# A change to a kernel

A Trainium2 kernel in Tile. Each change is traced through the code before it is run; then its result is given, and at the end why.

## The inputs

From the reference program:

~~~python
D_MODEL = 1024
BATCH = 1
SEQ = 256
DEPTH = 2
GRID_W = 64
CTX_LEN = 256
EPS = 1e-6
F32 = jnp.float32
MLA_HEADS = 8
MLA_NOPE = 64
MLA_ROPE = 32
MLA_V = 64
MLA_Q_LORA = 256
MLA_KV_LORA = 128
ROPE_NF = MLA_ROPE // 4
ROPE_BASE = 10000.0
Q_BLOCK = 128
HY_CH = 512
HY_ORDER = 2
HY_BANDS = 16
HY_EMB_DIM = 1 + 2 * HY_BANDS
HY_FILTER_WIDTH = 64
HY_SIN_FREQ = 1.0
HY_DECAY_TARGET = 1e-2
HY_FAST_DECAY = 0.3
HY_SLOW_DECAY = 1.5
HY_MIN_DECAY = math.log(HY_DECAY_TARGET) / HY_SLOW_DECAY
HY_MAX_DECAY = math.log(HY_DECAY_TARGET) / HY_FAST_DECAY
AB_IN = MLA_Q_LORA + MLA_KV_LORA + MLA_ROPE + (HY_ORDER + 1) * HY_CH
AB_OUT = MLA_HEADS * MLA_V + HY_CH
HG_EXPAND = 128
HG_HEADS = D_MODEL // HG_EXPAND
HG_WIDTH = HG_HEADS * HG_EXPAND
HG_CHUNK = 64
FFN_HIDDEN = 2816
N_EVEN = (DEPTH + 1) // 2
N_ODD = DEPTH // 2
kernel_name = 'hybrid_mla_hyena_hgrn2_prefix_dit'
~~~

The reference program's inputs, by name, type and shape:

~~~text
x: float32 [1, 256, 1024]
c: float32 [1, 1024]
ctx: float32 [1, 256, 1024]
c_ctx: float32 [1024]
mod_w: float32 [2, 1024, 6144]
mod_b: float32 [2, 6144]
norm1_g: float32 [2, 1024]
norm2_g: float32 [2, 1024]
ffn_w_up: float32 [2, 1024, 5632]
ffn_conv_w: float32 [2, 3, 5632]
ffn_conv_b: float32 [2, 5632]
ffn_w_down: float32 [2, 2816, 1024]
ab_w_in: float32 [1, 1024, 1952]
mla_q_norm_g: float32 [1, 256]
mla_w_q_b: float32 [1, 256, 768]
mla_kv_norm_g: float32 [1, 128]
mla_w_kv_b: float32 [1, 128, 1024]
hy_conv_w: float32 [1, 3, 1536]
hy_conv_b: float32 [1, 1536]
hy_w1: float32 [1, 33, 64]
hy_b1: float32 [1, 64]
hy_w2: float32 [1, 64, 64]
hy_b2: float32 [1, 64]
hy_w3: float32 [1, 64, 2048]
hy_bias: float32 [1, 2, 512]
ab_w_out: float32 [1, 1024, 1024]
hg_w_in: float32 [1, 1024, 5120]
hg_lb_logits: float32 [2, 2, 1024]
hg_norm_g: float32 [1, 128]
hg_w_out: float32 [1, 1024, 1024]
final_norm_g: float32 [1024]
~~~

## The kernel

This version passes the check below. Parts that the changes do not touch are left out, as marked.

~~~python
import math
from contextlib import ExitStack, contextmanager
import numpy as np
import concourse.bass as bass
import concourse.tile as tile
from concourse import mybir
F32 = mybir.dt.float32
F32R = mybir.dt.float32r
U8 = mybir.dt.uint8
AF = mybir.ActivationFunctionType
ALU = mybir.AluOpType
AX = mybir.AxisListType
PSUM = bass.MemoryType.PSUM
D = 1024
SEQ = 256
HID = 2816
NHB = HID // 128
EPS = 1e-6
def constants():
# ... lines 20 to 22 left out
    tp = np.arange(128)
# ... lines 24 to 37 left out
    lo, hi = math.log(1e-2) / 1.5, math.log(1e-2) / 0.3
# ... lines 39 to 41 left out
    rows = SEQ // 64
# ... lines 43 to 81 left out
GSB = 2
ENG = dict(pn=(0, 1, 0, 0), pt=(0, 0, 1, 0), q=1, kv=(1, 1), es=1, uh=0, po=1, pr=2, c1=0, zl=0, zh=2, hwh=1, hwl=2, am=(0, 0), sd=(0, 0), ov=1)
class Kern:
    def __init__(self, ctx, tc, A, out):
        self.tc, self.nc, self.A, self.out = tc, tc.nc, A, out
        self.ctx = ctx
        P = lambda name, bufs, **k: ctx.enter_context(tc.tile_pool(name=name, bufs=bufs, **k))
        self.const = P("const", 1)
        self.wp = P("wp", 1)
        self.RB, self.HB, self.hb = 2, 4, 4
        self.rawp, self.nraw = None, 0
        self.modb = "sc"
        self.tags, self.nmm = ["mm"], 0
    def pool(self, name, side="left"):
        return self.tc.tile_pool(name=name, bufs=1, side=side, reuse_waits="tile")
# ... lines 97 to 108 left out
    def cp(self, e, dst, src):
        return self.nc.scalar.copy(dst, src) if e == 1 else self.tt(e).tensor_copy(dst, src)
    def mul_s(self, e, dst, src, k):
        if e == 1:
            return self.nc.scalar.mul(dst, src, k)
        return self.tt(e).tensor_scalar(dst, src, k, None, op0=ALU.mult)
    def bank(self, tag):
        return self.ps.tile([128, 512], F32, tag=tag, bufs=self.nbank[tag], name=tag)
    def mmps(self):
        self.nmm += 1
        return self.bank(self.tags[self.nmm % len(self.tags)])
    def tpps(self):
        return self.bank("tp")
    def load_raw(self, W, kb0, nkb, c0, n):
        pool, bufs = self.wp, self.RB
        if self.rawp:
            self.nraw += 1
            if self.nraw % (self.RB + self.rawp[1]) >= self.RB:
                pool, bufs = self.rawp
        raw = pool.tile([128, 2048], F32, tag="raw", bufs=bufs, name="raw")
        v = raw[:, : nkb * n].rearrange("p (k n) -> p k n", k=nkb)
        dma = self.nc.sync.dma_start(
            out=v, in_=W[kb0 * 128 : (kb0 + nkb) * 128, c0 : c0 + n].rearrange("(k p) n -> p k n", p=128)
        )
        self.raw_dma = dma.ins
        return v
    def split_w(self, v, pool=None):
        nc = self.nc
        k, n = v.shape[1], v.shape[2]
        pool = pool or self.wp
        bufs = self.HB if pool is self.wp else self.hb
        hi = pool.tile([128, 1024], F32R, tag="hi", bufs=bufs, name="hi")
        lo = pool.tile([128, 1024], F32R, tag="lo", bufs=bufs, name="lo")
        hv = hi[:, : k * n].rearrange("p (k n) -> p k n", k=k)
        lv = lo[:, : k * n].rearrange("p (k n) -> p k n", k=k)
        nc.scalar.copy(hv, v)
        nc.vector.tensor_tensor(lv, v, hv.bitcast(F32), op=ALU.subtract)
        return hv, lv
    def mm3(self, ps, l, r, start, stop):
        mm = self.nc.tensor.matmul
        mm(ps, lhsT=l[0], rhs=r[0], start=start, stop=False)
        mm(ps, lhsT=l[0], rhs=r[1], start=False, stop=False)
        return mm(ps, lhsT=l[1], rhs=r[0], start=False, stop=stop)
# ... lines 152 to 157 left out
    def gemm_b(self, actf, kbs, tiles, W, wkb0, c0, n, evac, last=1, behind=()):
# ... lines 159 to 163 left out
        for g in groups:
            parts = []
            with self.after(behind if g is not groups[0] else ()):
                for c, m in g:
                    raw = self.load_raw(W, wkb0 + c, m, c0, n)
# ... lines 169 to 179 left out
    def setup(self):
        nc, A, const = self.nc, self.A, self.const
        ncol = sum(k for _, k in COLS)
        self.ones = const.tile([128, 128], F32R, name="ones")
        self.ident = const.tile([128, 128], F32, name="ident")
# ... lines 185 to 187 left out
        self.ah = const.tile([128, 8, 512], F32R, name="ah")
        self.al = const.tile([128, 8, 512], F32R, name="al")
# ... lines 190 to 196 left out
    def cv(self, name, i, n=1):
        o = OFF[name] + i
        return self.colt[:, o : o + n]
    def mod_chunk(self, layer, part, half):
        self.mod_finish(self.mod_row(layer, part, half), layer, part, half)
    def mod_row(self, layer, part, half):
        nc = self.nc
        c0 = part * D + half * 512
        ps = self.bank(self.modb)
        W = self.A["mod_w"][layer]
        ops = []
        for h in range(4):
            raw = self.modp.tile([128, 2, 512], F32, tag="mraw", bufs=self.MB, name="mraw")
            self.mod_dma = nc.sync.dma_start(out=raw, in_=W[h * 256 : h * 256 + 256, c0 : c0 + 512].rearrange("(k p) n -> p k n", p=128)).ins
            ops += [(self.cs[:, 2 * h + k, :], raw[:, k, :]) for k in range(2)]
        for n, (l, r) in enumerate(ops):
            j = n % 4
            pe = nc.tensor.matmul(ps[32 * j : 32 * j + 32, :], lhsT=l, rhs=r, start=(n < 4), stop=(n >= len(ops) - 4),
                                  tile_position=(0, 32 * j))
        self.mod_pe = pe.ins
        row = self.modp.tile([128, 512], F32, tag="modrow", bufs=1, name="modrow")
        nc.scalar.copy(row, ps)
        return row
    def mod_finish(self, row, layer, part, half):
        nc = self.nc
        pc = self.bank(self.modb)
        for b in range(4):
            pe = nc.tensor.transpose(pc[:, self.tok(b)], row[:, self.tok(b)], self.ident)
        self.mod_pe = pe.ins
        dst = self.modc[:, layer, part, half * 4 : half * 4 + 4, :]
        bias = self.cv("mod_b", layer * 48 + part * 8 + half * 4, 4).unsqueeze(2).broadcast_to((128, 4, 2))
        nc.vector.tensor_reduce(dst, pc.rearrange("p (b j r) -> p b r j", b=4, j=4)[:, :, 0:2, :], axis=AX.X, op=ALU.add)
        nc.vector.tensor_tensor(dst, dst, bias, op=ALU.add)
        if part in (1, 4):
            gname = "norm1_g" if part == 1 else "norm2_g"
            gc = self.cv(gname, layer * 8 + half * 4, 4).unsqueeze(2).broadcast_to((128, 4, 2))
            sc = self.scal[:, layer, part // 3, half * 4 : half * 4 + 4, :]
            nc.vector.scalar_tensor_tensor(sc, dst, 1.0, gc, op0=ALU.add, op1=ALU.mult)
    def mod_vec(self, layer, part, half, seqs):
        nc = self.nc
        c0 = part * D + half * 512
        W = self.A["mod_w"][layer]
        acc = [self.modp.tile([128, 512], F32, tag="macc", bufs=2, name="macc") for s in seqs]
        for h in range(4):
            raw = self.modp.tile([128, 2, 512], F32, tag="mraw", bufs=self.MB, name="mraw")
            nc.sync.dma_start(out=raw, in_=W[h * 256 : h * 256 + 256, c0 : c0 + 512].rearrange("(k p) n -> p k n", p=128))
            for k in range(2):
                for s in seqs:
                    c, w = self.cs[:, 2 * h + k, s : s + 1], raw[:, k, :]
                    if h == 0 and k == 0:
                        nc.vector.tensor_scalar(acc[s], w, c, None, op0=ALU.mult)
                    else:
                        nc.vector.scalar_tensor_tensor(acc[s], w, c, acc[s], op0=ALU.mult, op1=ALU.add)
        for s in seqs:
            pc = self.bank(self.modb)
            for b in range(4):
                nc.tensor.transpose(pc[:, self.tok(b)], acc[s][:, self.tok(b)], self.ident)
            dst = self.modc[:, layer, part, half * 4 : half * 4 + 4, s]
            nc.vector.tensor_reduce(dst, pc.rearrange("p (b r) -> p b r", b=4), axis=AX.X, op=ALU.add)
            nc.vector.tensor_tensor(dst, dst, self.cv("mod_b", layer * 48 + part * 8 + half * 4, 4), op=ALU.add)
            if part in (1, 4):
                gc = self.cv("norm1_g" if part == 1 else "norm2_g", layer * 8 + half * 4, 4)
                nc.vector.scalar_tensor_tensor(self.scal[:, layer, part // 3, half * 4 : half * 4 + 4, s], dst, 1.0, gc,
                                               op0=ALU.add, op1=ALU.mult)
    def gate_rows(self, pool, G, layer, part, seqs, parts=None, tag=("gdg", 1), e=2):
# ... lines 262 to 264 left out
        one = self.ident.unsqueeze(1).broadcast_to((128, 4, 128))
# ... lines 266 to 285 left out
        hi = pool.tile([128, 8, n], F32R, tag="ghi", bufs=1, name="ghi")
        lo = pool.tile([128, 8, n], F32R, tag="glo", bufs=1, name="glo")
        nc.vector.tensor_copy(hi, g)
        nc.vector.tensor_tensor(lo, g, hi.bitcast(F32), op=ALU.subtract)
# ... lines 290 to 311 left out
    def modulate(self, pool, xns, s, layer, which, kps=range(4)):
        nc = self.nc
        for kp in kps:
            tp = self.tpps()
# ... lines 316 to 321 left out
            for b in range(2):
                k = 2 * kp + b
                act = nc.scalar.activation(h[:, b, :], tp[:, b * 256 : b * 256 + 256], AF.Identity,
                                     scale=self.scal[:, layer, which, k, s : s + 1],
                                     bias=self.modc[:, layer, 3 * which, k, s : s + 1])
# ... lines 327 to 331 left out
    def tile_mod(self, pool, xn, t, layer, which, q):
        nc = self.nc
        tp = self.tpps()
# ... lines 335 to 337 left out
        for k in range(4):
            self.mod_act = nc.scalar.activation(h[:, k, :], tp[:, self.tok(k)], AF.Identity,
                                                scale=self.scal[:, layer, which, q + k, 0:1],
                                                bias=self.modc[:, layer, 3 * which, q + k, 0:1]).ins
        return h
    def tile_split(self, h, t, q):
        hi, lo = self.ah[:, q : q + 4, self.tok(t)], self.al[:, q : q + 4, self.tok(t)]
# ... lines 345 to 348 left out
    def after(self, anchors):
        with ExitStack() as st:
            for a in anchors:
                st.enter_context(self.tc.issue_after(a))
            yield
# ... lines 354 to 372 left out
    def conv3(self, y, ps, nseq, w, b):
        nc = self.nc
        nc.scalar.activation(y, ps, AF.Identity, scale=w[1], bias=b)
        yv = y.rearrange("p (s t) -> p s t", s=nseq)
        pv = ps.rearrange("p (s t) -> p s t", s=nseq)
        nc.vector.scalar_tensor_tensor(yv[:, :, 1:], pv[:, :, : SEQ - 1], w[0], yv[:, :, 1:], op0=ALU.mult, op1=ALU.add)
        nc.vector.scalar_tensor_tensor(yv[:, :, : SEQ - 1], pv[:, :, 1:], w[2], yv[:, :, : SEQ - 1], op0=ALU.mult, op1=ALU.add)
    def ffn_load(self, layer, b0):
        W = self.A["ffn_w_up"][layer]
# ... lines 382 to 389 left out
    def ffn(self, pool, gpool, layer, nseq, G, fillers, sss, first=None, behind=(), ahead={}):
        nc, A = self.nc, self.A
        ntok = nseq * 256
        tiles = list(range(2 * nseq))
# ... lines 394 to 399 left out
        for p0, p1 in parts:
            for b0 in range(p0, p1, 2):
# ... lines 402 to 404 left out
                for sp in range(spl):
                    for b in (b0, b0 + 1):
                        o = (b - b0) * 128
                        for kind, r in ((0, rg), (1, rv)):
                            if sp == 0:
                                if (b, kind) in ps:
                                    continue
                                if (b, kind) not in wt:
                                    with self.after(behind if b0 == 0 else ()):
                                        wt[b, kind] = self.split_w(r[:, :, o : o + 128])
                                ps[b, kind] = self.mmps()
                            h, l = wt[b, kind]
                            c = slice(sp * w, sp * w + w)
                            for k in range(8):
                                self.mm3(ps[b, kind][:, c], (h[:, k, :], l[:, k, :]),
                                         (self.ah[:, k, c], self.al[:, k, c]), k == 0, k == 7)
                        if sp == spl - 1:
                            ys = []
                            for kind in range(2):
                                y = pool.tile([128, ntok], F32, tag=f"y{kind}", bufs=2, name="y")
                                blk = kind * 22 + b
                                self.conv3(y, ps[b, kind][:, :ntok], nseq, [cw(0, blk), cw(1, blk), cw(2, blk)],
                                           self.cv("ffn_conv_b", layer * 44 + blk))
                                ys.append(y)
                            nc.scalar.activation(ys[0], ys[0], AF.Silu)
                            nc.gpsimd.tensor_tensor(ys[1], ys[0], ys[1], op=ALU.mult)
                            nc.scalar.copy(gh[:, b - p0, :], ys[1])
                            nc.vector.tensor_tensor(gl[:, b - p0, :], ys[1], gh[:, b - p0, :].bitcast(F32), op=ALU.subtract)
                if fillers:
                    fillers.pop(0)()
            gt = lambda kb, t: (gh[:, kb, t * 128 : t * 128 + 128], gl[:, kb, t * 128 : t * 128 + 128])
            mkres = self.resid(gpool, G, sss if p1 == NHB else None)
            for c in range(2):
                self.gemm_b(gt, list(range(p1 - p0)), tiles, Wd, p0, c * 512, 512, mkres(c),
                            last=2 if (c == 1 and p1 == NHB) else 1)
                if fillers:
                    fillers.pop(0)()
    def sin_reduced(self, pool, out, ps, bias):
        nc = self.nc
        n = ps.shape[1]
        C1, C2, C3 = 6.28125, 0.0019350051879882812, 3.019916e-07
# ... lines 446 to 448 left out
        nc.vector.tensor_scalar(a, ps, bias, None, op0=ALU.add)
        nc.vector.tensor_scalar(k, a, 1.0 / (2.0 * math.pi), MAGIC, op0=ALU.mult, op1=ALU.add)
        nc.vector.tensor_scalar(k, k, -MAGIC, None, op0=ALU.add)
        for c in (C1, C2, C3):
# ... lines 453 to 455 left out
    def spec_features(self, tmp):
        nc, A = self.nc, self.A
# ... lines 458 to 469 left out
        ps = self.tpps()
        nc.tensor.matmul(ps[:64, :256], lhsT=w1, rhs=z, start=True, stop=True)
        self.sin_reduced(tmp, a1, ps[:64, :256], b1)
        ps = self.tpps()
        nc.tensor.matmul(ps[:64, :256], lhsT=w2, rhs=a1, start=True, stop=True)
        self.sin_reduced(tmp, a2[:64, :], ps[:64, :256], b2)
        ps = self.tpps()
        for _ in range(5):
            nc.tensor.matmul(ps[:, :256], lhsT=self.cs[:, 0:4, :], rhs=self.cs[:, :, :], start=True, stop=True)
        nc.sync.dma_start(out=self.ident, in_=A["ident"])
        self.spec_in = (a2, w3)
    def spec_tables(self, sp, tmp):
        nc, A = self.nc, self.A
# ... lines 483 to 487 left out
    def spec_order(self, o, kp, tmp):
        nc, A = self.nc, self.A
# ... lines 490 to 493 left out
        for par in range(2):
            hf = tmp.tile([128, 512], F32, tag="hf", bufs=1, name="hf")
            hb = tmp.tile([128, 512], F32, tag="hb", bufs=1, name="hb")
            for d, h in ((0, hf), (1, hb)):
                pp = self.mmps()
# ... lines 499 to 503 left out
            p = tmp.tile([128, 512], F32, tag="hp", bufs=2, name="hp")
            m = tmp.tile([128, 512], F32, tag="hmn", bufs=2, name="hmn")
            nc.vector.tensor_tensor(p, hf, hb, op=ALU.add)
            nc.gpsimd.tensor_tensor(m, hf, hb, op=ALU.subtract)
            pm.append((p, m))
        for ri in range(2):
            E, O = self.mmps(), self.mmps()
            nc.tensor.matmul(E, lhsT=self.dft[:, ri, :], rhs=pm[0][ri], start=True, stop=True)
            nc.tensor.matmul(O, lhsT=self.dft[:, 2 + ri, :], rhs=pm[1][ri], start=True, stop=True)
            es = tmp.tile([128, 512], F32, tag="es", bufs=1, name="es")
            nc.scalar.copy(es, E)
            nc.vector.tensor_tensor(self.K[o][:, ri, :], es, O, op=ALU.add)
            nc.vector.tensor_tensor(self.K[o][:, 2 + ri, :], es, O, op=ALU.subtract)
    def long_conv(self, pool, src, s, o, hf, evac, dve=0):
        nc = self.nc
        tp = self.bank("cv")
        for par in range(2):
            for c in range(2):
                sv = src[:, 2 * hf + c, s * 256 : s * 256 + 256].rearrange("p (t two) -> p two t", two=2)[:, par, :]
                nc.tensor.transpose(tp[:, par * 256 + c * 128 : par * 256 + c * 128 + 128], sv, self.ident)
        uh = pool.tile([128, 512], F32R, tag="uh", bufs=1, name="uh")
# ... lines 525 to 530 stand in the diff
                self.mm3(P[:, ri * 256 : ri * 256 + 256], [d[:, b, :] for d in self.dftr], (uh[:, x], ul[:, x]), True, True)
        es = pool.tile([128, 512], F32, tag="uw", bufs=2, name="es")
        self.cp(ENG["es"], es, E)
        am = [pool.tile([128, 512], F32, tag=f"ua{x}", bufs=1, name="ua") for x in range(2)]
        nc.vector.tensor_tensor(am[0], es, O, op=ALU.add)
        nc.vector.tensor_tensor(am[1], es, O, op=ALU.subtract)
        K = self.K[o]
        sd = []
        for x in range(2):
            eng = nc.vector if x < dve else nc.gpsimd
            a = am[x]
            av = a.rearrange("p (r c) -> p r c", r=2)
            t = pool.tile([128, 512], F32, tag="uw", bufs=2, name="ut1")
            k0 = K[:, 2 * x : 2 * x + 2, hf * 256 : hf * 256 + 256]
            k1 = self.fap(K[:, 2 * x + 1, hf * 256 : hf * 256 + 1], 0, [[-512, 2], [1, 256]])
            eng.tensor_tensor(t.rearrange("p (r c) -> p r c", r=2), av, k0, op=ALU.mult)
            eng.tensor_tensor(av, av, k1, op=ALU.mult)
            eng.tensor_tensor(t[:, :256], t[:, :256], t[:, 256:], op=ALU.subtract)
            eng.tensor_tensor(t[:, 256:], a[:, :256], a[:, 256:], op=ALU.add)
# ... lines 550 to 555 stand in the diff
            for par in range(2):
                for ri in range(2):
# ... lines 558 to 563 stand in the diff
        nc = self.nc
        sh = pool.tile([96, 256], F32, tag="rsh", bufs=1, name="rsh")[64:96, :]
        nc.vector.stream_shuffle(sh, v, [i ^ 8 for i in range(32)])
        nc.vector.tensor_tensor(sh, sh, self.rope_t[64:96, 1, :], op=ALU.mult)
        nc.vector.tensor_tensor(v, v, self.rope_t[64:96, 0, :], op=ALU.mult)
        nc.vector.tensor_tensor(v, v, sh, op=ALU.add)
    def tok(self, t):
        return slice(t * 128, t * 128 + 128)
    def mla_z(self, pool, behind):
        nc, A = self.nc, self.A
# ... lines 574 to 576 left out
        def evac(t, ps):
            z = pool.tile([128, 416], F32, tag="zq", bufs=4, name="zq")
            nc.vector.tensor_copy(z, ps[:, :416])
            nc.scalar.activation(sq, z[:, :256], AF.Square, accum_out=ss[:, t : t + 1])
            nc.scalar.activation(sq[:, :128], z[:, 256:384], AF.Square, accum_out=ss[:, 4 + t : 5 + t])
            zq[t] = z
        self.gemm_b(self.act_t, list(range(8)), [0, 1, 2, 3], A["ab_w_in"][0], 0, 0, 416, evac, behind=behind)
        self.zq, self.mss = zq, ss
    def mla_first(self, mp, pool):
        nc, A = self.nc, self.A
# ... lines 587 to 594 left out
        for b in range(3):
            tp = self.tpps()
            for t in range(4):
                nc.tensor.transpose(tp[:, self.tok(t)], zq[t][:, b * 128 : b * 128 + 128], self.ident)
            tmp = pool.tile([128, 512], F32, tag="ztmp", bufs=1, name="ztmp")
            g = self.cv("mla_q_norm_g", b) if b < 2 else self.cv("mla_kv_norm_g", 0)
            nc.scalar.mul(tmp, tp, g)
            nc.vector.tensor_copy(self.zh[:, b, :], tmp)
            nc.vector.tensor_tensor(self.zl[:, b, :], tmp, self.zh[:, b, :].bitcast(F32), op=ALU.subtract)
        tp = self.tpps()
        for t in range(4):
            nc.tensor.transpose(tp[:96, self.tok(t)], zq[t][:, 320:416], self.ident)
        self.kt = [mp.tile([96, 512], F32, name=f"kt{i}") for i in range(3)]
        kr = self.kt[0][64:96, :]
        nc.scalar.copy(kr, tp[64:96, :])
        self.rope(pool, kr[:, 0:256])
        for i in (1, 2):
            nc.scalar.copy(self.kt[i][64:96, :], kr)
        r = self.load_raw(A["mla_w_kv_b"][0], 0, 1, 0, 1024)
        kvh, kvl = self.split_w(r)
        ov = self.const.tile([128, 2, 4, 512], F32, tag="xo", bufs=1, name="ov")
        self.v, self.o = ov[:, 0], ov[:, 1]
        vw = lambda w: w[:, 0, :].rearrange("p (h c) -> p h c", h=8)[:, :, 64:128]
        for t in range(4):
            ps = self.mmps()
            self.mm3(ps.rearrange("p (h c) -> p h c", h=8), (self.zh[:, 2, self.tok(t)], self.zl[:, 2, self.tok(t)]),
                     (vw(kvh), vw(kvl)), True, True)
            self.cp(ENG["ov"], self.v[:, t, :], ps)
    def head_weights(self, pool, hp):
        nc, A = self.nc, self.A
        raw = pool.tile([128, 512], F32, tag="hraw", bufs=1, name="hraw")
        nc.sync.dma_start(out=raw[:, :384].rearrange("p (k n) -> p k n", k=2),
                          in_=A["mla_w_q_b"][0][:, hp * 192 : hp * 192 + 192].rearrange("(k p) n -> p k n", p=128))
        nc.sync.dma_start(out=raw[:, 384:].rearrange("p (h c) -> p h c", h=2),
                          in_=A["mla_w_kv_b"][0][:, hp * 256 : hp * 256 + 256].rearrange("p (h c) -> p h c", h=2)[:, :, :64])
        h = pool.tile([128, 512], F32R, tag="hwh", bufs=1, name="hwh")
        l = pool.tile([128, 512], F32R, tag="hwl", bufs=1, name="hwl")
# ... lines 632 to 638 stand in the diff
        ps = self.bank("sc")
        qbh, qbl = [w[:, :384].rearrange("p (k n) -> p k n", k=2) for w in self.hw]
        kvh, kvl = [w[:, 384:] for w in self.hw]
        for k in range(2):
            c = slice((h % 2) * 96, (h % 2) * 96 + 96)
            self.mm3(ps[:96, :], (qbh[:, k, c], qbl[:, k, c]), (self.zh[:, k, :], self.zl[:, k, :]), k == 0, k == 1)
        q = pool.tile([96, 512], F32, tag="q", bufs=2, name="q")
        self.mul_s(ENG["q"], q, ps[:96, :], 1.0 / math.sqrt(96.0))
        self.rope(pool, q[64:96, 0:256])
        if h % 2 == 0:
            ps = self.bank("sc")
# ... lines 650 to 676 stand in the diff
        for s in range(2):
            nj = 4 if s == 0 else 2
            for j in range(nj):
                for i in range(2):
                    h = 2 * b + i
                    nc.tensor.matmul(po[64 * i : 64 * i + 64, s * 256 : s * 256 + 256],
                                     lhsT=self.v[:, 4 - nj + j, h * 64 : h * 64 + 64], rhs=self.pt[i][s][:, j, :],
                                     start=(j == 0), stop=(j == nj - 1), tile_position=(0, 64 * i))
        if direct:
            self.mla_out(b, po)
        else:
            self.cp(ENG["po"], self.o[:, b, :], po)
    def mla_out(self, b, src=None):
        nc = self.nc
        src = self.o[:, b, :] if src is None else src
# ... lines 692 to 708 stand in the diff
            self.nc.sync.dma_start(out=self.x[:, 2 * s : 2 * s + 2, :],
                                   in_=self.A[name][0].rearrange("(t p) d -> p t d", p=128))
    def layer0(self):
        nc, A, tc = self.nc, self.A, self.tc
        with ExitStack() as lc:
            sp = lc.enter_context(self.pool("hysp"))
            vrx = ExitStack()
            with self.banks("start", mm=4, tp=2, sc=2):
                hctx, rctx = ExitStack(), ExitStack()
                k0 = rctx.enter_context(self.pool("k0", "right"))
                s2x = ExitStack()
                s2 = s2x.enter_context(self.pool("spec"))
                with self.pool("n1", "right") as np_, self.pool("start", "right") as st:
                    self.modp, self.MB = st, 8
                    self.spec_features(s2)
                    nc.scalar.activation(self.cs[:, :, 0], self.cv("c", 0, 8), AF.Silu)
                    nc.scalar.activation(self.cs[:, :, 1], self.cv("c_ctx", 0, 8), AF.Silu)
# ... lines 726 to 728 left out
                    self.mod_chunk(0, 0, 0)
                    self.load_x()
                    self.mod_chunk(0, 1, 0)
                    sss = [self.new_ss() for _ in range(4)]
# ... lines 733 to 736 left out
                    rowc = self.mod_row(0, 0, 1)
# ... lines 738 to 740 left out
                    self.mod_finish(rowc, 0, 0, 1)
                    self.mod_chunk(0, 1, 1)
# ... lines 743 to 746 left out
                m1 = m1x.enter_context(self.pool("mla1", "right"))
                self.rope_t = sp.tile([96, 2, 256], F32, name="rope_t")
                with self.after([self.mod_dma]):
                    nc.sync.dma_start(out=self.rope_t[64:96].rearrange("p a b -> p (a b)"), in_=A["rope"])
                    nc.sync.dma_start(out=self.colt[:, NC0:], in_=A["cols1"])
                nc.gpsimd.tensor_scalar(self.ones, self.ident, 0.0, 1.0, op0=ALU.mult, op1=ALU.add)
# ... lines 753 to 756 left out
                s2x.close()
                vxp = lc.enter_context(self.pool("vx"))
                vx = [vxp.tile([128, 4, 512], F32, tag=f"vx{i}", bufs=1, name=f"vx{i}") for i in range(2)]
                hp = hctx.enter_context(self.pool("hyc"))
                mctx = ExitStack()
                mp = mctx.enter_context(self.pool("mla"))
            with self.banks("attn", mm=2, sc=2, cv=2, tp=1, po=1):
                self.hy_proj(vx, 0, second)
                self.hy_proj(vx, 1)
                self.mla_first(mp, m1)
                self.lower_bounds(m1)
                self.mask = self.const.tile([128, 5, 32], U8, name="mask")
                mraw = m1.tile([128, 160], F32, name="mraw")
# ... lines 770 to 797 stand in the diff
                        hi = self.ah[:, 4 + 2 * hf : 6 + 2 * hf, s * 256 : s * 256 + 256]
                        lo = self.al[:, 4 + 2 * hf : 6 + 2 * hf, s * 256 : s * 256 + 256]
                        self.cp(ENG["zh"], hi, z)
                        self.tt(ENG["zl"]).tensor_tensor(lo, z, hi.bitcast(F32), op=ALU.subtract)
                mctx.close()
                hctx.close()
                lc.close()
            fb = ExitStack()
            fb.enter_context(self.banks("ffn0", mm=5, tp=2, sc=1))
            with self.pool("abo") as hp, self.pool("g1") as g1p:
                G = g1p.tile([128, 2, D], F32, name="G1")
                self.modb = "sc"
                self.load_x()
                self.gate_rows(g1p, G, 0, 2, (0, 1), None, ("gdg", 2), 0)
                vrx.close()
                sss = [self.new_ss() for _ in range(4)]
                mk = self.resid(hp, G)
# ... lines 815 to 818 left out
                mk = self.resid(hp, G, sss)
                w = [self.half_weights(0, A["ab_w_out"][0], c, hp) for c in range(2)]
                n2 = vrx.enter_context(self.pool("n2", "right"))
                E = mybir.EngineType
                xn = []
                with tc.manual_schedule(engines={E.PE, E.DVE, E.Activation}):
                    for i in range(8):
# ... lines 826 to 829 left out
                        if i in (2, 4):
                            xn.append(self.normed(n2, sss[i // 2 - 1], i // 2 - 1))
# ... lines 832 to 834 left out
                with self.after(s0):
                    self.norm_mod(n2, sss, (1,), 0, 1)
                vrx.close()
        with fb:
            with self.pool("ffn0") as fp, self.pool("ffn0g") as fg:
                self.modp, self.MB = fp, 4
                G = fg.tile([128, 2, D], F32, name="G2")
                self.rawp, self.nraw = (fg, 1), -1
                def first_gate(h):
                    with self.after(norm):
                        self.mod_vec(0, 5, h, (0, 1))
                norm = self.anchors
                fl = [lambda h=h: first_gate(h) for h in range(2)]
                fl += [lambda p=p, h=h: self.mod_vec(1, p, h, (0, 1) if p < 2 else (0,)) for p in range(6) for h in range(2)]
                h1 = fl[1]
                fl[1] = lambda: (h1(), self.gate_rows(fg, G, 0, 5, (0, 1)))
                self.sss = [self.new_ss() for _ in range(4)]
# ... lines 852 to 854 left out
    def half_weights(self, kb0, W, c, pool=None):
        raw = self.load_raw(W, kb0, 4, c * 512, 512)
        return [self.split_w(raw[:, s : s + 2, :], pool) for s in (0, 2)]
    def gemm_half(self, kb0, w, t, evac):
        ps = self.mmps()
        for k in range(4):
            h, l = w[k // 2]
            self.mm3(ps, self.act_t(kb0 + k, t), (h[:, k % 2, :], l[:, k % 2, :]), k == 0, k == 3)
# ... lines 863 to 868 left out
    def lower_bounds(self, pool):
        nc = self.nc
        lg = self.cv("hg_lb_logits", 0, 32).rearrange("p (d r) -> p d r", d=2)
# ... lines 872 to 876 left out
        nc.scalar.activation(e, e, AF.Exp)
        nc.vector.tensor_tensor(m, e[:, 0, :], e[:, 1, :], op=ALU.add)
        nc.vector.reciprocal(m, m)
# ... lines 880 to 884 left out
    def gla_proj(self, pool, hp, behind=((), (), (), ())):
        nc, A = self.nc, self.A
        W = A["hg_w_in"][0]
        pq = self.mmps()
        raw = self.load_raw(W, 0, 8, hp * 256, 256)
        for i in range(2):
            with self.after(behind[i]):
                h, l = self.split_w(raw[:, :, i * 128 : i * 128 + 128])
            for k in range(8):
                self.mm3(pq[:, i * 256 : i * 256 + 256], (h[:, k, :], l[:, k, :]),
                         (self.ah[:, k, :256], self.al[:, k, :256]), k == 0, k == 7)
# ... lines 896 to 900 left out
        K = pool.tile([128, 2, 2, 512], F32, tag="gK", bufs=2, name="gK")
        for d in range(2):
            raw = self.load_raw(W, 0, 8, (1 + d) * D + hp * 256, 256)
            for i in range(2):
                with self.after(behind[2 + i] if d == 0 else ()):
                    h, l = self.split_w(raw[:, :, i * 128 : i * 128 + 128])
                ps = self.mmps()
                for k in range(8):
                    self.mm3(ps, (h[:, k, :], l[:, k, :]), (self.ah[:, k, :], self.al[:, k, :]), k == 0, k == 7)
                hd = 2 * hp + i
# ... lines 911 to 917 left out
    def gla_chain(self, pool, q, F, K):
# ... lines 919 to 945 left out
        for lv in range(8):
# ... lines 947 to 961 left out
            elif lv < 7:
                if lv == 5:
                    pa = self.bank("ga")
                    pv = pa.rearrange("p (j c) -> p j c", j=4)
# ... lines 966 to 980 left out
            else:
# ... lines 982 to 985 left out
                X = pool.tile([128, 4, 128], F32, tag="gX", bufs=2, name="gX")
# ... lines 987 to 1004 left out
    def gla_state(self, pool, hp, K):
        nc = self.nc
        pS = self.bank("ga")
        for i in range(2):
            tp = self.tpps()
# ... lines 1010 to 1012 left out
            kt = pool.tile([128, 4, 128], F32, tag="gkt", bufs=2, name="gkt")
# ... lines 1014 to 1019 left out
        S = pool.tile([128, 4, 128], F32, tag="gS", bufs=GSB, name="gS")
        nc.scalar.copy(S.rearrange("p a b -> p (a b)"), pS)
        return S
    def gla_out(self, pool, hp, att, X, Q, K, S=None, later=False):
        nc = self.nc
        S = self.gla_state(pool, hp, K) if S is None else S
        po = self.bank("ga")
        for i in range(2):
            hd = 2 * hp + i
            vc = slice(hd * 128, hd * 128 + 128)
            for t in range(2):
                j = 2 * i + t
                o = po[:, self.tok(j)]
                mm = nc.tensor.matmul
# ... lines 1034 to 1048 left out
    def gla_turn(self, hp, os_):
        nc = self.nc
        tp = self.tpps()
# ... lines 1052 to 1054 left out
    def layer1(self, g4):
        nc, A = self.nc, self.A
        W = A["hg_w_in"][0]
        with ExitStack() as bk:
# ... lines 1059 to 1061 left out
            with self.pool("hg") as hg:
# ... lines 1063 to 1068 left out
                def gate(c):
                    raw = self.load_raw(W, 0, 8, 4 * D + c * 256, 256)
# ... lines 1071 to 1080 left out
                def gated(c, sg):
                    sv = sg.rearrange("p (a b) -> p a b", a=2)
                    nc.vector.tensor_tensor(sv, sv, self.oT[:, 2 * c : 2 * c + 2, :], op=ALU.mult)
                    hi, lo = self.ah[:, 2 * c : 2 * c + 2, 256:512], self.al[:, 2 * c : 2 * c + 2, 256:512]
                    nc.scalar.copy(hi, sv)
                    nc.vector.tensor_tensor(lo, sv, hi.bitcast(F32), op=ALU.subtract)
                def out_weights(kbs, pool=None):
                    w = {}
                    for kb in kbs[::2]:
                        raw = self.load_raw(A["hg_w_out"][0], kb, 2, 0, D)
                        for i in range(2):
                            w[kb + i] = self.split_w(raw[:, i : i + 1, :], pool)
                    return w
                def part_out(acc, w, order):
                    for k, j in order:
                        c = slice(j // 2 * 512, j // 2 * 512 + 512)
                        h, l = w[k]
                        self.mm3(acc[j], self.act_t(k, j % 2 + 2), (h[:, 0, c], l[:, 0, c]), k == 0, k == 7)
                self.modb = "ga"
                G = hg.tile([128, 1, D], F32, name="G3")
                self.gate_cols(G, 1, 2)
                with self.pool("gla") as gp:
                    pr = self.gla_proj(gp, 0, ((), (), self.anch[0], self.anch[1]))
                    ch = self.gla_chain(gp, *pr)
                    values(0)
                    pr = self.gla_proj(gp, 1)
                    self.gla_out(gp, 0, *ch)
                    ch = self.gla_chain(gp, *pr)
                    pr = self.gla_proj(gp, 2)
                    self.gla_out(gp, 1, *ch)
                    ch2 = self.gla_chain(gp, *pr)
                    pr = self.gla_proj(gp, 3)
                    ch3 = self.gla_chain(gp, *pr)
                    values(1)
                    S = [self.gla_state(gp, 2, ch2[3]), self.gla_state(gp, 3, ch3[3])]
                    self.gla_out(gp, 2, *ch2, S[0])
                    o3 = self.gla_out(gp, 3, *ch3, S[1], True)
# ... lines 1118 to 1120 left out
                    acc = [self.mmps() for _ in range(4)]
                    w = out_weights([0, 1, 2, 3])
                    with self.tc.manual_schedule(engines={mybir.EngineType.PE}):
# ... lines 1124 to 1127 left out
                with self.pool("hgo") as hgo:
                    kbs = [4, 5, 6, 7]
                    sss = [self.new_ss() for _ in range(2)]
                    mk = self.resid(hgo, G, sss)
                    g4p = g4.enter_context(self.pool("g4", "right"))
# ... lines 1133 to 1135 left out
                    E = mybir.EngineType
                    with self.tc.manual_schedule(engines={E.PE, E.DVE, E.Activation}):
# ... lines 1138 to 1143 left out
                        def split(b, kind):
                            wt[b, kind] = self.split_w(raws[kind][:, :, b * 128 : b * 128 + 128])
                        out = lambda t, c: part_out(acc, w, [(k, 2 * c + t) for k in kbs])
                        res = lambda t, c: mk(c)(t, acc[2 * c + t])
                        split(0, 0)
                        split(0, 1)
# ... lines 1150 to 1163 left out
                        def block(kind, t):
                            if t == 0:
                                ps[0, kind] = self.mmps()
                            h, l = wt[0, kind]
                            for k in range(8):
                                self.mm3(ps[0, kind][:, self.tok(t)], (h[:, k, :], l[:, k, :]), self.act_t(k, t), k == 0, k == 7)
# ... lines 1170 to 1172 left out
                        split(1, 0)
# ... lines 1174 to 1179 left out
                        split(1, 1)
# ... lines 1181 to 1183 left out
                self.tags = ["mm"] * 4 + ["ga"] * 2
            with self.pool("ffn1") as fp:
                fg = fp.tile([128, D], F32, name="fg")
                nc.scalar.dma_start(out=fg, in_=A["final_norm_g"].partition_broadcast(128))
                sss = [self.new_ss() for _ in range(2)]
# ... lines 1189 to 1199 left out
                    nc.scalar.mul(x0, x0, r)
                    nc.scalar.dma_start(out=self.out[t * 128 : t * 128 + 128, :512], in_=x0)
                    nc.vector.scalar_tensor_tensor(x1, x1, r, fg[:, 512:], op0=ALU.mult, op1=ALU.mult)
                    nc.sync.dma_start(out=self.out[t * 128 : t * 128 + 128, 512:], in_=x1)
    def run(self):
        self.XN = 4
# ... lines 1206 to 1216 stand in the diff
            self.layer1(g4)
def build(tc, A, out):
    with ExitStack() as ctx:
        Kern(ctx, tc, A, out).run()
_INS = ["x", "ctx", "mod_w", "mod_b", "ffn_w_up", "ffn_w_down", "ab_w_in", "mla_w_q_b", "mla_w_kv_b", "hy_w3", "hy_bias",
        "ab_w_out", "hg_w_in", "hg_w_out", "final_norm_g"]
def kernel(**inputs):
# ... lines 1224 to 1226 left out
    arrays, A = {}, {}
    for name, a in host(inputs).items():
        arrays[f"in_{name}_dram"] = a
        A[name] = nc.dram_tensor(f"in_{name}_dram", a.shape, mybir.dt.from_np(a.dtype), kind="ExternalInput").ap()
# ... lines 1231 to 1235 left out
~~~

## The check

Each version is built for the chip and then run in the instruction-level simulator with its race detector on. The run must end, and the outputs must be finite and agree with the reference within bounds. A version can fail by a data race, a semaphore race, a deadlock, NaN or inf, wrong values, a read of memory that it has not written, or a refusal by the build. The simulator fills memory that was never written with NaN and refuses most reads of bytes that still belong to an earlier tile. Tile gives a tile its slot at its first write; tiles of one tag take their slots in the order in which the code first writes them, while other ready work may be reordered; a deadlock over slots is found when the kernel is built. The race detector takes semaphore waits and drains, with what follows from them, as order. Queue order serves between TensorE's matmuls and transposes, except in the row-tile case below; on another engine it does not order a compute instruction's write after an earlier compute instruction's read, whatever the distance. It also counts as data races, when nothing orders them, two engines on one PSUM bank and 32-partition quadrant, reads included; two matmuls from different row tiles of one tiling mode into one bank and quadrant; and two Pool instructions in which different Q7 cores both read or both write the same 16 partitions, the cores being counted from each operand's start partition. A wait on an engine's compute instruction covers its earlier compute instructions. Most reads of SBUF or PSUM bytes last written under another tensor's name are refused, padding included.

## Change 1, to the kernel above

~~~diff
--- before.py
+++ after.py
@@ -525,6 +525,7 @@
         ul = pool.tile([128, 512], F32R, tag="ul", bufs=1, name="ul")
         self.cp(ENG["uh"], uh, tp)
         nc.vector.tensor_tensor(ul, tp, uh.bitcast(F32), op=ALU.subtract)
+        yield
         E, O = self.bank("cv"), self.bank("cv")
         for ri in range(2):
             for P, b, x in ((E, ri, slice(0, 256)), (O, 2 + ri, slice(256, 512))):
@@ -550,6 +551,7 @@
             sd.append(t)
         self.tt(ENG["sd"][0]).tensor_tensor(am[0], sd[0], sd[1], op=ALU.add)
         self.tt(ENG["sd"][1]).tensor_tensor(am[1], sd[0], sd[1], op=ALU.subtract)
+        yield
         ps = self.bank("cv")
         pv = ps.rearrange("p (c r t) -> p c r t", c=2, r=2)
         for c in range(2):
@@ -558,6 +560,7 @@
                     nc.tensor.matmul(pv[:, c, par, :], lhsT=am[par][:, ri * 256 + c * 128 : ri * 256 + c * 128 + 128],
                                      rhs=self.dft[:, 4 + 2 * par + ri, :], start=(ri == 0), stop=(ri == 1))
         evac(pv)
+        yield
     def conv_dst(self, v, s, hf):
         return v[:, 2 * hf : 2 * hf + 2, s * 256 : s * 256 + 256].rearrange("p c (t two) -> p c two t", two=2)
     def rope(self, pool, v):
@@ -632,7 +635,7 @@
         self.cp(ENG["hwh"], h, raw)
         self.tt(ENG["hwl"]).tensor_tensor(l, raw, h.bitcast(F32), op=ALU.subtract)
         self.hw = (h, l)
-    def mla_head(self, pool, h):
+    def head_proj(self, pool, h):
         nc = self.nc
         if h % 2 == 0:
             self.head_weights(pool, h // 2)
@@ -650,27 +653,34 @@
             self.mm3(ps, (kvh, kvl), (self.zh[:, 2, :], self.zl[:, 2, :]), True, True)
             for i in range(2):
                 self.cp(ENG["kv"][i], self.kt[(h + i) % 3][:64, :], ps[64 * i : 64 * i + 64, :])
-        k = self.kt[h % 3]
         sums = pool.tile([128, 4], F32, tag="sums", bufs=2, name="sums")
         ri = pool.tile([128, 4], F32, tag="ri", bufs=2, name="ri")
         ptx = pool.tile([128, 4, 256], F32, tag="ptx", bufs=self.PT, name="ptx")
         ptc = pool.tile([128, 2, 256], F32, tag="ptc", bufs=self.PT, name="ptc")
-        for t in range(4):
-            c0, n = (0, 512) if t < 2 else (256, 256)
-            sc = self.bank("sc")
-            nc.tensor.matmul(sc[:, :n], lhsT=q[:, self.tok(t)], rhs=k[:, c0 : c0 + n], start=True, stop=True)
-            nm = pool.tile([128, 1], F32, tag="nm", bufs=4, name="nm")
-            nc.vector.tensor_reduce(nm, sc[:, :n], axis=AX.X, op=ALU.max, negate=True)
-            p = pool.tile([128, 512], F32, tag="p", bufs=2, name="p")
-            nc.scalar.activation(p[:, :n], sc[:, :n], AF.Exp, bias=nm, accum_out=sums[:, t : t + 1])
-            nc.vector.reciprocal(ri[:, t : t + 1], sums[:, t : t + 1])
-            self.mul_s(ENG["pn"][t], p[:, :n], p[:, :n], ri[:, t : t + 1])
-            tp = self.tpps()
-            for j in range(n // 128):
-                nc.tensor.transpose(tp[:, j * 128 : j * 128 + 128], p[:, j * 128 : j * 128 + 128], self.ident)
-            dst = (ptx if t < 2 else ptc)[:, :, (t % 2) * 128 : (t % 2) * 128 + 128]
-            self.cp(ENG["pt"][t], dst, tp[:, :n].rearrange("p (j c) -> p j c", c=128))
+        self.head[h] = q, sums, ri, (ptx, ptc), [None] * 4
         self.pt[h % 2] = (ptx, ptc)
+    def head_scores(self, pool, h, t):
+        nc = self.nc
+        q, sums, ri, _, ps = self.head[h]
+        c0, n = (0, 512) if t < 2 else (256, 256)
+        sc = self.bank("sc")
+        nc.tensor.matmul(sc[:, :n], lhsT=q[:, self.tok(t)], rhs=self.kt[h % 3][:, c0 : c0 + n], start=True, stop=True)
+        nm = pool.tile([128, 1], F32, tag="nm", bufs=4, name="nm")
+        nc.vector.tensor_reduce(nm, sc[:, :n], axis=AX.X, op=ALU.max, negate=True)
+        p = pool.tile([128, n], F32, tag=f"p{n}", bufs=2, name="p")
+        nc.scalar.activation(p, sc[:, :n], AF.Exp, bias=nm, accum_out=sums[:, t : t + 1])
+        nc.vector.reciprocal(ri[:, t : t + 1], sums[:, t : t + 1])
+        self.mul_s(ENG["pn"][t], p, p, ri[:, t : t + 1])
+        ps[t] = p
+    def head_turn(self, h, t):
+        nc = self.nc
+        _, _, _, pt, ps = self.head[h]
+        n = 512 if t < 2 else 256
+        tp = self.tpps()
+        for j in range(n // 128):
+            nc.tensor.transpose(tp[:, j * 128 : j * 128 + 128], ps[t][:, j * 128 : j * 128 + 128], self.ident)
+        dst = pt[t // 2][:, :, (t % 2) * 128 : (t % 2) * 128 + 128]
+        self.cp(ENG["pt"][t], dst, tp[:, :n].rearrange("p (j c) -> p j c", c=128))
     def mla_pv(self, b, direct):
         nc = self.nc
         po = self.bank("po")
@@ -692,17 +702,25 @@
         nc.scalar.copy(self.ah[:, b, :], src)
         nc.vector.tensor_tensor(self.al[:, b, :], src, self.ah[:, b, :].bitcast(F32), op=ALU.subtract)
     def hy_proj(self, vx, c, behind=()):
+        for step in self.hy_steps(vx, c, behind):
+            step()
+    def hy_steps(self, vx, c, behind=()):
         nc, A = self.nc, self.A
-        raw = self.load_raw(A["ab_w_in"][0], 0, 8, 416 + c * 256, 256)
-        for i in range(2):
+        st = {}
+        def step(i, k):
             b = 2 * c + i
-            with self.after(behind):
-                h, l = self.split_w(raw[:, :, i * 128 : i * 128 + 128])
-            ps = self.mmps()
-            for k in range(8):
-                self.mm3(ps, (h[:, k, :], l[:, k, :]), (self.ah[:, k, :], self.al[:, k, :]), k == 0, k == 7)
-            self.conv3(vx[b // 4][:, b % 4, :], ps, 2, [self.cv("hy_conv_w", tap * 12 + b) for tap in range(3)],
-                       self.cv("hy_conv_b", b))
+            if i == 0 and k == 0:
+                st["raw"] = self.load_raw(A["ab_w_in"][0], 0, 8, 416 + c * 256, 256)
+            if k == 0:
+                with self.after(behind):
+                    st["w"] = self.split_w(st["raw"][:, :, i * 128 : i * 128 + 128])
+                st["ps"] = self.mmps()
+            (h, l), ps = st["w"], st["ps"]
+            self.mm3(ps, (h[:, k, :], l[:, k, :]), (self.ah[:, k, :], self.al[:, k, :]), k == 0, k == 7)
+            if k == 7:
+                self.conv3(vx[b // 4][:, b % 4, :], ps, 2, [self.cv("hy_conv_w", tap * 12 + b) for tap in range(3)],
+                           self.cv("hy_conv_b", b))
+        return [lambda i=i, k=k: step(i, k) for i in range(2) for k in range(8)]
     def load_x(self):
         self.x = self.const.tile([128, 4, D], F32, tag="xo", bufs=1, name="x")
         for s, name in ((0, "x"), (1, "ctx")):
@@ -770,28 +788,86 @@
                 nc.sync.dma_start(out=mraw, in_=A["mask"])
                 nc.gpsimd.tensor_copy(self.mask.rearrange("p a b -> p (a b)"), mraw)
                 m1x.close()
-                def conv1(s, hf, dve=0):
-                    self.long_conv(hp, vx[0], s, 0, hf, lambda pv: self.cp(ENG["c1"], self.conv_dst(vx[0], s, hf), pv), dve)
-                def conv2(s, hf, dve=0):
+                def conv1(s, hf, dve):
+                    return self.long_conv(hp, vx[0], s, 0, hf, lambda pv: self.cp(ENG["c1"], self.conv_dst(vx[0], s, hf), pv), dve)
+                def conv2(s, hf):
                     def ev(pv):
                         x2 = self.conv_dst(vx[2], s, hf)
                         nc.vector.tensor_tensor(x2, pv, x2, op=ALU.mult)
-                    self.long_conv(hp, vx[1], s, 1, hf, ev, dve)
-                def hy(c):
-                    if c == 4:
-                        rctx.close()
-                        vx.append(vxp.tile([128, 4, 512], F32, tag="vx0", bufs=1, name="vx2"))
-                        self.modp, self.MB = vrx.enter_context(self.pool("modab", "right")), 2
-                        self.modb = "mm"
-                    self.hy_proj(vx, c)
+                    return self.long_conv(hp, vx[1], s, 1, hf, ev)
                 def prod(hf):
                     x1, y1 = vx[1][:, 2 * hf : 2 * hf + 2, :], vx[0][:, 2 * hf : 2 * hf + 2, :]
                     self.tt(ENG["pr"]).tensor_tensor(x1, x1, y1, op=ALU.mult)
-                with self.pool("mla2") as m2:
-                    for op, *a in self.ORDER:
-                        {"H": lambda h: self.mla_head(m2, h), "c1": conv1, "c2": conv2, "hy": hy, "pr": prod,
-                         "pv": self.mla_pv, "mo": self.mla_out, "mod": self.mod_chunk,
-                         "modv": lambda *p: self.mod_vec(*p, (0, 1))}[op](*a)
+                def third():
+                    rctx.close()
+                    vx.append(vxp.tile([128, 4, 512], F32, tag="vx0", bufs=1, name="vx2"))
+                    self.modp, self.MB = vrx.enter_context(self.pool("modab", "right")), 2
+                    self.modb = "mm"
+                    fill.extend(self.hy_steps(vx, 4) + self.hy_steps(vx, 5))
+                def mods(*chunks):
+                    for c in chunks:
+                        rows = []
+                        fill.append(lambda c=c, rows=rows: rows.append(self.mod_row(*c)))
+                        fill.append(lambda c=c, rows=rows: self.mod_finish(rows[0], *c))
+                fill = self.hy_steps(vx, 2) + self.hy_steps(vx, 3)
+                convs = [lambda: conv1(1, 0, 2), lambda: conv1(0, 0, 1), lambda: conv1(0, 1, 1), lambda: conv1(1, 1, 1),
+                         lambda: conv2(1, 0), lambda: conv2(0, 0), lambda: conv2(1, 1), lambda: conv2(0, 1)]
+                live = {}
+                def run(n):
+                    for _ in range(min(n, len(fill))):
+                        fill.pop(0)()
+                def do(ops):
+                    for o in ops.split():
+                        if o[0] == "f":
+                            run(int(o[1:]))
+                        elif o[0] == "v":
+                            self.mla_pv(int(o[1:]), int(o[1:]) > 1)
+                        elif o[0] == "p":
+                            prod(int(o[1:]))
+                        elif o == "third":
+                            third()
+                        else:
+                            c = int(o[1:])
+                            if o[0] == "A":
+                                live[c] = convs[c]()
+                            next(live[c])
+                def slot(m2, h, one, two, three, last):
+                    S, T = (lambda t: self.head_scores(m2, h, t)), (lambda t: self.head_turn(h, t))
+                    S(0)
+                    S(1)
+                    do(one)
+                    S(2)
+                    do("f1")
+                    S(3)
+                    if h < 7:
+                        self.head_proj(m2, h + 1)
+                    do(two)
+                    T(0)
+                    do(three)
+                    T(1)
+                    do("f1")
+                    T(2)
+                    do("f1")
+                    T(3)
+                    do(last)
+                self.head = {}
+                with self.pool("mla2") as m2, tc.manual_schedule(engines={mybir.EngineType.PE}):
+                    do("A0")
+                    self.head_proj(m2, 0)
+                    do("f2 B0 A1 f3 B1 f1")
+                    slot(m2, 0, "f2 A2 f1", "f2", "B2 f1", "f1 C0 f2")
+                    slot(m2, 1, "f2 A3 f1", "f2", "C1 p0 f1", "B3 f3")
+                    slot(m2, 2, "v0 f2", "f2 C2", "f1", "f9 C3 p1 third")
+                    slot(m2, 3, "A4 f3", "f2", "B4 f1", "f3 A5")
+                    slot(m2, 4, "v1 f2", "B5 f2", "f1", "f3 C4")
+                    slot(m2, 5, "A6 f3", "f2", "B6 f1", "f9 C5 A7")
+                    mods((0, 2, 0), (0, 3, 1), (0, 4, 1), (0, 3, 0), (0, 4, 0), (0, 2, 1))
+                    slot(m2, 6, "v2 f1", "B7 f1", "f1", "C6")
+                    slot(m2, 7, "f1", "f1", "C7", "f1 f1")
+                    do("v3")
+                    self.mla_out(1)
+                    self.mla_out(0)
+                    do("f20")
                 for hf in range(2):
                     for s in range(2):
                         z = vx[2][:, 2 * hf : 2 * hf + 2, s * 256 : s * 256 + 256]
@@ -1206,11 +1282,6 @@
         self.PT = 2
         self.pt = [None, None]
         self.anch = {}
-        self.ORDER = [("c1", 1, 0, 2), ("c1", 0, 0, 1), ("H", 0), ("hy", 2), ("c1", 0, 1, 1), ("H", 1), ("pv", 0, False), ("hy", 3),
-                      ("H", 2), ("c1", 1, 1, 1), ("pr", 1), ("pr", 0), ("H", 3), ("hy", 4), ("hy", 5), ("pv", 1, False), ("H", 4),
-                      ("H", 5), ("c2", 1, 0, 0), ("pv", 2, True), ("c2", 1, 1, 0), ("c2", 0, 0, 1), ("mod", 0, 2, 0), ("c2", 0, 1, 0),
-                      ("H", 6), ("H", 7), ("pv", 3, True), ("mod", 0, 3, 1), ("mo", 1), ("mo", 0), ("mod", 0, 4, 1), ("mod", 0, 3, 0),
-                      ("mod", 0, 4, 0), ("mod", 0, 2, 1)]
         self.setup()
         self.layer0()
         with ExitStack() as g4:
~~~

### Trace

**Step 1. The hunks in order.**
- `long_conv` becomes a generator with three yields. Part A makes `tp`, `uh`, `ul`; part B makes `E`, `O`, `es`, `am`, `sd`; part C makes `ps` and calls `evac`. Tags: `cv` (2 banks), `uh`, `ul`, `ua0`, `ua1` (bufs 1), `uw` (bufs 2).
- `mla_head` splits into `head_proj`, `head_scores`, `head_turn`. `p` splits into tags `p512` and `p256`, bufs 2 each. `self.pt[h % 2]` is now set in `head_proj`.
- `hy_proj` becomes a list of 16 steps, one per (i, k), sharing `st`.
- The `ORDER` loop is replaced by `fill`, `convs`, `run`, `do`, `slot` and a printed sequence under `manual_schedule` for PE.
- `ORDER` itself is removed.

**Step 2. Which part each letter runs.** `A` executes `live[c] = convs[c]()` and then `next(live[c])`, so it ends at the first yield, after `ul`. `B` runs to the second yield, after the final writes of `am[0]` and `am[1]`. `C` runs the matmuls with `lhsT=am[par]` and the evacuation. All conv calls are made, none is dropped: c 0 to 7 each get an A, a B and a C in the strings (A7 in slot 5, B7 in slot 6, C7 in slot 7).

**Step 3. Order of the first trips.** The prologue is `do("A0")`, `head_proj(0)`, `"f2 B0 A1 f3 B1 f1"`. Slot 0 has one = `"f2 A2 f1"`, three = `"B2 f1"`, last = `"f1 C0 f2"`. The conv order is therefore A0 B0 A1 B1 A2 B2 C0, then in slot 1 A3 C1 B3, then in slot 2 C2 and C3. Three convolutions pass B before the first C.

**Step 4. Can `ua0` and `ua1` hold this?** The allocation is `am = [pool.tile([128, 512], F32, tag=f"ua{x}", bufs=1, name="ua") for x in range(2)]`. Conv 0's `am[0]` is written in B0 and last read in C0 by `nc.tensor.matmul(pv[:, c, par, :], lhsT=am[par]...`. Its slot is released after all its accessors, C0's matmuls among them. Conv 1's `am[0]` is first written in B1 by `nc.vector.tensor_tensor(am[0], es, O, op=ALU.add)`. With one slot, that write depends on C0's matmuls. Before the change C followed B within one call, so the slot was free by the next B. The dependency alone is not yet a cycle; PE must be shown to be unable to reach C0.

**Step 5. The `cv` banks by hand.** Tiles of the tag in code order are tp0, E0, O0, tp1, E1, O1, tp2, E2, O2, ps0. There are two slots, a and b.
- tp0 in a, E0 in b. O0 takes a once `uh` and `ul` have read tp0.
- `es` copies E0 out, freeing b; tp1 takes b. Conv 0's `am` writes read O0, freeing a.
- E1 takes a, and O1 takes b after tp1 is read.
- `es` of conv 1 frees a; tp2 takes a. `uh` and `ul` were freed by B1's matmuls, so tp2 can be read and a freed again.
- E2 takes a. O2 needs b, held by O1.
- O1 is read only by the two `am` writes of conv 1, and these wait for conv 0's `am` slot, that is, for C0.
- C0 writes ps0, which comes after O2 in the tag and after B2 on the pinned PE.

So O2 waits for O1's release, which waits for conv 1's `am`, which waits for C0, which waits for O2. The cycle closes. `es` does not break it: `uw` has two slots and conv 0's are free after its last `am` writes.

**Step 6. Could reordering open the cycle?** `manual_schedule(engines={mybir.EngineType.PE})` covers the block, so C0's matmuls stand behind B2's. Even without it, ps0 is first written after O2 under the tag order. Moving vector or Pool work changes nothing, since the wait is for a slot. No printed line gives `ua` a second buffer.

**Step 7. Does `self.pt` still name the right head?** `self.pt[h % 2] = (ptx, ptc)` runs in `head_proj(h)`. Slot 0 projects head 1, slot 1 projects head 2, and that sets `self.pt[0]` to head 2's tiles. Slot 2 then begins with S(0), S(1) and `v0`. `mla_pv(0)` reads `rhs=self.pt[i][s][:, j, :]`, so for i = 0 it gets head 2's `ptx`, whose first write is T(0) later in slot 2. Head 0's probabilities are not used at all. The same holds for `v1` in slot 4 and `v2` in slot 6, while `v3` after slot 7 sees heads 6 and 7. This is a second fault: a read in code order of a tile with no earlier write. Whether tracing stops on it is not shown, and the Trainium skill does not say.

**Step 8. Scores and turns.** S(0) and S(1) hold the two `p512` slots, S(2) and S(3) the two `p256` slots, and T(0) to T(3) release them before the next head's S. `sc` has two banks and every score bank is read out by vector and scalar work with no later PE need. `nm` has 4 slots. `head_proj(h + 1)` for even h + 1 writes `kt[(h+1)%3]` and `kt[(h+2)%3]`, never `kt[h%3]`. The rope rows 64:96 of all three were filled in `mla_first`. These places hold. The `p256` tag adds 2 KiB per partition; the total cannot be formed from the printed lines.

**Step 9. Filler steps.** Steps (i, 0) create `ps` and the split, and (i, 7) runs `conv3`. Start and stop are k == 0 and k == 7 over one bank, and other matmuls between them go to other banks, so the accumulation bits of that bank stay. Before `third` the counts are 6 in the prologue, 3 + 2 + 1 + 3 plus the two inner `f1` and one more `f1` in slot 0, and `run` stops at `len(fill)`; slot 2's `f9` drains the rest of the 32. `vx0` of projection 4 is then requested after C3 and p1, and p0 follows C0 and C1, which produce its half 0. That order is right.

**Step 10. Weighing.** Two faults stand. The stale `self.pt` would show as a read of unwritten data if a build were reached, with an outside chance that it stops the build during tracing. The slot cycle of steps 4 to 6 comes from single-buffered `ua0`/`ua1` with B1 and B2 ahead of C0, exists on every schedule, and is found when the kernel is built, ahead of any simulated read. The forecast is a deadlock over slots.

Verdict before the run: it deadlocks (chance of passing: 3 in 100).

### Result

The version deadlocked.

~~~text
DeadlockException: Deadlock detected!
Tile x_2401 (needed by I-2402, InstDMACopy from kernel.py::727) is waiting for a slot of tag 'xo' of pool 'const' (bufs=1); all of that tag's slots are held by ov_821.
Tile raw_2441 (needed by I-2442, InstDMACopy from kernel.py::130) is waiting for a slot of tag 'raw' (without tag= or offset=, a tile's tag is its name) of pool 'wp' (bufs=2); all of that tag's slots are held by raw_1501, raw_1771.
Tile ua_984 (needed by I-986, InstTensorTensor from kernel.py::536) is waiting for a slot of tag 'ua0' of pool 'hyc' (bufs=1); all of that tag's slots are held by ua_934.
Tile hi_1630 (needed by I-1632, InstTensorCopy from kernel.py::144) is waiting for a slot of tag 'hi' (without tag= or offset=, a tile's tag is its name) of pool 'wp' (bufs=4); all of that tag's slots are held by hi_1037, hi_1167, hi_1288, hi_1503.
Tile cv_1095 (needed by I-1099, InstMatmult from kernel.py::149) is waiting for a slot of tag 'cv' (without tag= or offset=, a tile's tag is its name) of pool 'ps_attn' (bufs=2); all of that tag's slots are held by cv_1094, cv_969.
Tile hraw_1890 (needed by I-1891, InstDMACopy from kernel.py::629) is waiting for a slot of tag 'hraw' (without tag= or offset=, a tile's tag is its name) of pool 'mla2' (bufs=1); all of that tag's slots are held by hraw_1536.
Tile hwh_1539 (needed by I-1541, InstTensorCopy from kernel.py::110) is waiting for a slot of tag 'hwh' (without tag= or offset=, a tile's tag is its name) of pool 'mla2' (bufs=1); all of that tag's slots are held by hwh_1234.
If the tiles on a line above must be live at the same time, raise bufs= for their tag or give some of them another tag.
  line 1303, in kernel: with tile.TileContext(nc, schedule_with_timeline_sim=True) as tc:
~~~

## Trying a fix

Steps 4 to 6 found it: ua_984 is conv 1's `am[0]`, ua_934 conv 0's, and cv_1095 is O2, facing E2 (cv_1094) and O1 (cv_969). C0 must precede B2, which costs no SBUF. Step 7's stale `self.pt` is mended too, by head number.

~~~diff
--- before.py
+++ after.py
@@ -691,5 +691,5 @@
                     h = 2 * b + i
                     nc.tensor.matmul(po[64 * i : 64 * i + 64, s * 256 : s * 256 + 256],
-                                     lhsT=self.v[:, 4 - nj + j, h * 64 : h * 64 + 64], rhs=self.pt[i][s][:, j, :],
+                                     lhsT=self.v[:, 4 - nj + j, h * 64 : h * 64 + 64], rhs=self.head[h][3][s][:, j, :],
                                      start=(j == 0), stop=(j == nj - 1), tile_position=(0, 64 * i))
         if direct:
@@ -856,5 +856,5 @@
                     self.head_proj(m2, 0)
                     do("f2 B0 A1 f3 B1 f1")
-                    slot(m2, 0, "f2 A2 f1", "f2", "B2 f1", "f1 C0 f2")
+                    slot(m2, 0, "f2 A2 f1", "f2", "C0 B2 f1", "f1 f2")
                     slot(m2, 1, "f2 A3 f1", "f2", "C1 p0 f1", "B3 f3")
                     slot(m2, 2, "v0 f2", "f2 C2", "f1", "f9 C3 p1 third")
~~~

`ps` of C0 follows tp2, which takes E1's bank once `es` has copied it. C0 then frees `ua0` and `ua1`, conv 1's `am` writes free O1, and B2 gets both banks. Every later B stands at most one ahead of the missing C. Filler counts and buffers are unchanged. `v0` now reads heads 0 and 1, before T(0) of head 2 claims a `ptx` slot. The left-out lines remain the main risk. Chance of passing: 82 in 100.

The patched version passed the check.

The run confirms the two edits together in the simulator; the patched version was not run on a chip. It cures the slot cycle and gives up only B2's lead over C0, while B1 still runs ahead. "C0 must precede B2" is too strong: a second buffer for `ua0` and `ua1` would also break the cycle, if space allows. The change to `self.head[h][3][s]` was not tested alone.

## Why change 1 failed

Two rules decide: first writes of one tag keep code order, as the check's statement says, and a slot is free only after the last use of the tile that holds it. The passing kernel was protected because one `long_conv` call issued all three parts.

On a chip. The build stops while the instructions are being ordered, so no program exists and nothing reaches a chip.

The trace in hindsight. Steps 4 to 6 decided it.

Step 9 is false: "slot 2's `f9` drains the rest of the 32". Recounted, the prologue runs 6, slot 0 runs 12 and slot 1 runs 12, making 30, and slot 2's `v0 f2` takes the last 2, so `f9` finds nothing. The forecast did not rest on it.

Step 7's second fault holds in the code, but no run showed its message. The first result settles that the stale `self.pt` does not stop the build before the slot cycle does. The patched version removes that read, and its pass does not show what the stale entry alone would have done.

To carry over. When one routine is cut into stages and several instances are interleaved on an engine held in code order, list each tag that has fewer slots than instances in flight, with the last reader of the tile that holds the slot. Check that nothing this reader needs or stands behind, be it a bank or an earlier instruction of that engine, waits for the first write that wants the slot.
